# A change to a kernel

A Trainium2 kernel in raw Bass. Each change is traced through the code before it is run; then its result is given, and at the end why.

## The inputs

From the reference program:

~~~python
D_MODEL = 1024
BATCH = 1
SEQ = 1024
DEPTH = 1
DEC_BATCH = 8
DEC_SEQ = 8
PAST_LEN = 256
PAGE_SIZE = 128
ATT_WIDTH = D_MODEL // 2
SSM_WIDTH = D_MODEL - ATT_WIDTH
HEAD_DIM = 64
V_DIM = 2 * HEAD_DIM
N_HEADS = ATT_WIDTH // V_DIM
SSM_GROUP = 16
N_SSM_GROUPS = SSM_WIDTH // SSM_GROUP
SSM_STATE = 64
N_EXPERTS = 16
N_EXPERT_GROUPS = 4
EXPERTS_PER_GROUP = N_EXPERTS // N_EXPERT_GROUPS
TOP_K = 2
D_EXPERT = 512
Q_BLOCK = 128
DN_ALPHA = (2 * DEPTH) ** 0.25
DN_BETA = (8 * DEPTH) ** -0.25
LN_EPS = 1e-5
RMS_EPS = 1e-5
kernel_name = "hymba_s5_diffattn_moe_deepnorm_step"
~~~

The reference program's inputs, by name, type and shape:

~~~text
x_prompt: float32 [1, 1024, 1024]
x_sample: float32 [8, 8, 1024]
cache_k: float32 [1, 20, 128, 4, 128]
cache_v: float32 [1, 20, 128, 4, 128]
state_ssm_re: float32 [1, 8, 32, 64]
state_ssm_im: float32 [1, 8, 32, 64]
page_table: int32 [8, 2]
w_in: float32 [1, 1024, 2048]
w_out: float32 [1, 1024, 1024]
ln1_g: float32 [1, 1024]
ln1_b: float32 [1, 1024]
ln2_g: float32 [1, 1024]
ln2_b: float32 [1, 1024]
lambda_q1: float32 [1, 64]
lambda_k1: float32 [1, 64]
lambda_q2: float32 [1, 64]
lambda_k2: float32 [1, 64]
subln_g: float32 [1, 128]
ssm_lambda_re: float32 [1, 32, 64]
ssm_lambda_im: float32 [1, 32, 64]
ssm_log_dt: float32 [1, 32]
ssm_b_re: float32 [1, 32, 64, 16]
ssm_b_im: float32 [1, 32, 64, 16]
ssm_c_re: float32 [1, 32, 16, 64]
ssm_c_im: float32 [1, 32, 16, 64]
ssm_d: float32 [1, 512]
ssm_w_glu: float32 [1, 512, 512]
ssm_b_glu: float32 [1, 512]
router_w: float32 [1024, 16]
router_bias: float32 [16]
moe_w_gate: float32 [1, 16, 1024, 512]
moe_w_up: float32 [1, 16, 1024, 512]
moe_w_down: float32 [1, 16, 512, 1024]
~~~

## The kernel

This version passes the check below. Parts that the changes do not touch are left out, as marked.

~~~python
from contextlib import ExitStack
import numpy as np
import concourse.bass as bass
from concourse import mybir
F32 = mybir.dt.float32
I32 = mybir.dt.int32
F32R = mybir.dt.float32r
ALU = mybir.AluOpType
ACT = mybir.ActivationFunctionType
AX = mybir.AxisListType
P = 128
D = 1024
KD = D // P
SEQ = 1024
NB_DEC, T_DEC = 8, 8
NS = NB_DEC * T_DEC
N = SEQ + NS
QB = SEQ // P
NBLK = QB + 1
H = 4
DH = 64
W = 512
PAGE = 128
NPG = 2
PAST = NPG * PAGE
# ... lines 26 to 29 left out
G, GC, ST = 32, 16, 64
PR = G // 2
E, EG = 16, 4
# ... lines 33 to 36 left out
ALPHA = 2.0 ** 0.25
LAM_INIT = 0.8 - 0.6
SLOTB = 128
NSB = (2 * N) // SLOTB + E + 3
USED_PAIRS = (2 * N) // SLOTB // 2
WCOLS = KD * FE * 2 + KF * D
GATE_AT, UP_AT, DOWN_AT = 0, KD * FE, 2 * KD * FE
V_AT = NBLK * W
WG_AT = V_AT + 2 * W
SHARE_AT = 2 * NBLK * W
PIECES = ((GATE_AT, UP_AT), (UP_AT, DOWN_AT), (DOWN_AT, WCOLS))
def rows(b):
    return P if b < QB else NS
def semaphores(nc, stage):
    taken = []
    stage.callback(nc.all_engine_barrier, sem_only=True)
    stage.callback(lambda: nc.clear_and_free_semaphores(taken))
    def sem(name):
        taken.append(nc.alloc_semaphore(name))
        return taken[-1]
    return sem
class Chain:
    def __init__(self, eng, sem):
        self.eng, self.sem, self.n = eng, sem, 0
    def __call__(self, ins):
        self.n += 1
        ins.then_inc(self.sem, 1)
        self.eng.wait_ge(self.sem, self.n)
# ... lines 65 to 69 left out
        sem = semaphores(nc, c)
        biases = sb("bias", [P, H - 1, SEQ])
        bias = [s.bias0] + [biases[:, h, :] for h in range(H - 1)]
        S = [[sb(f"S{k}{j}", [P, SEQ]) for j in range(2)] for k in range(2)]
# ... lines 74 to 94 left out
            def _(sp):
                for h in range(H):
                    if h > 0:
                        sp.dma_start(s.qT[h], s.qd[:, h, :]).then_inc(q_in[h], 16)
                        sp.dma_start(bias[h], io["c_bias"][:, h, :]).then_inc(bias_in[h], 16)
                    else:
                        vd = io["new_v_prompt"][0, 0].rearrange("(b p) h d -> p b (h d)", p=P)
                        for k, (a, b) in enumerate(V_PARTS):
                            sp.dma_start(s.v[:, a:b, :], vd[:, a:b, :]).then_inc(v_in[k], 16)
                        sp.dma_start(s.v[0:NS, QB, :], io["new_v_sample"][0].rearrange("b t h d -> (b t) (h d)")) \
                            .then_inc(vs_in, 16)
                sp.dma_start(s.ptab[:, :], io["page_table"].rearrange("(o b) n -> o (b n)", o=1)).then_inc(tab_in, 16)
                sp.wait_ge(tab_in, 16)
                load_pages(sp, io, s, "cache_k", s.kc, k_in)
                sp.dma_start(s.gT[:, :, :, :], s.gd.rearrange("(k p) t n -> p k (t n)", p=P)).then_inc(g_in, 16)
                sp.wait_ge(k_in, 16 * NB_DEC * NPG)
                sp.wait_ge(g_in, 16)
                sp.wait_ge(vs_in, 16)
# ... lines 113 to 146 left out
            def _(pe):
                scores(pe, 0)
                scores(pe, 1)
                for n in range(len(steps)):
                    if n + 2 < len(steps):
                        scores(pe, n + 2)
                    turn(pe, n)
                    if n >= 1:
                        values(pe, n - 1)
                values(pe, len(steps) - 1)
            @block.gpsimd
            def _(pool):
                nc.gpsimd.memset(s.qf[:, :, :], 0.0).then_inc(zeroed, 1)
                nc.gpsimd.memset(s.qm, 0.0).then_inc(zeroed, 1)
                pool.wait_ge(zeroed, 2)
                for h in range(H):
                    if h > 0:
                        pool.wait_ge(q_in[h], 16)
                    for j in range(2):
                        r = slice(DH * j, DH * j + DH)
                        new = s.qT[h][r, SEQ:N].rearrange("p (c e t) -> p e c t", e=2, t=T_DEC)
                        for e in range(2):
                            every = s.qf[r, h, NS * e:NS * (e + 1)].rearrange("p (c x) -> p c x", x=2 * T_DEC)
                            nc.gpsimd.tensor_copy(every[:, :, T_DEC * j:T_DEC * (j + 1)], new[:, e, :, :])
                            nc.gpsimd.tensor_copy(own_columns(s.qm, r, h, e, j), new[:, e, :, :])
# ... lines 172 to 253 left out
def sample(nc, io, s):
    KC = PAST + NS
# ... lines 256 to 258 left out
        sem = semaphores(nc, c)
# ... lines 260 to 264 left out
        sel = sb("sel", [P, 2])
# ... lines 266 to 269 left out
        new = [s.raw[:, V_AT + 2 * KC + NS * k:V_AT + 2 * KC + NS * (k + 1)] for k in range(H)]
# ... lines 271 to 287 left out
            def _(sp):
                sp.dma_start(two[:, :], io["c_two"]).then_inc(m["consts_in"], 16)
                sp.dma_start(sel[:, :], io["c_sel"]).then_inc(m["consts_in"], 16)
                sp.dma_start(bs[:, :, :], io["c_bias_s"]).then_inc(m["consts_in"], 16)
                load_pages(sp, io, s, "cache_v", vc, m["v_in"])
                sp.dma_start(s.wg, io["ssm_w_glu"][0].rearrange("(k p) n -> p k n", p=P)).then_inc(m["glu_in"], 16)
                sp.wait_ge(m["glu_in"], 16)
            @block.gpsimd
            def _(pool):
                for k in range(H):
                    nc.gpsimd.memset(own[k][:, :], 0.0).then_inc(m["zeroed"], 1)
# ... lines 299 to 402 left out
            def _(act):
                def keep_keys(h):
                    for g in range(4):
                        act.wait_ge(m["k_turned"], 4 * h + g + 1)
                        if h >= 2 and g == 0:
                            act.wait_ge(m["scored"], h - 1)
                        nc.scalar.activation(keys_of(h, 2 * g, 2), psK[g][:, :], ACT.Copy).then_inc(m["k_kept"], 1)
                def exp(h):
                    act.wait_ge(m["negated"], h + 1)
                    nc.scalar.activation(Ex[h % 2][:, :], Ex[h % 2][:, :], ACT.Exp, bias=st[:, h, 1:2],
                                         accum_out=st[:, h, 2:3]).then_inc(m["exped"], 1)
                keep_keys(0)
                keep_keys(1)
                exp(0)
                keep_keys(2)
                exp(1)
                keep_keys(3)
                exp(2)
                exp(3)
                for h in range(H):
                    act.wait_ge(m["o_out"], h + 1)
                    if h >= 1:
                        act.wait_ge(m["squared"], h)
                    nc.scalar.activation(sq, s.o[0:NS, QB, h * P:(h + 1) * P], ACT.Square,
                                         accum_out=s.ss[0:NS, QB, h:h + 1]).then_inc(m["squared"], 1)
def own_columns(qm, r, h, e, j):
    at = (h * NB_DEC + e) * NS + j * T_DEC
    step = 2 * (NS + T_DEC)
    return qm[r, at:at + 4 * step].rearrange("p (c x) -> p c x", x=step)[:, :, 0:T_DEC]
MAGIC = 1.5 * 2.0 ** 23
# ... lines 433 to 435 left out
def wide(ap, n):
    return ap.unsqueeze(2).to_broadcast([ap.shape[0], ap.shape[1], n])
def mid(ap, n):
    return ap.unsqueeze(1).to_broadcast([ap.shape[0], n, ap.shape[1]])
QP = 4
NQ = PR // QP
GQ = 2 * QP
QPAR = 4 * QP * GC + 2 * QP * 2 * GC + GQ * GC
RING = 5
# ... lines 445 to 451 left out
def project_scan(nc, io, s):
# ... lines 453 to 468 left out
        return NS if tiles[i][0] in ("us", "vs") else rows(tiles[i][1]) if tiles[i][0] == "kn" else P
# ... lines 470 to 476 left out
    with ExitStack() as c:
        sb = lambda n, sh, dt=F32: c.enter_context(nc.sbuf_tensor(n, sh, dt))
        sem = semaphores(nc, c)
# ... lines 480 to 482 left out
        raw = s.early[:, :].rearrange("p (n w) -> p n w", n=RING)
# ... lines 484 to 486 left out
        place = sb("tables", [P, 4096])
# ... lines 488 to 517 left out
        bank = [c.enter_context(nc.psum_tensor(f"pa{i}", [P, 512], F32)) for i in range(8)]
        X = bank[4:8]
# ... lines 520 to 1106 left out
def mix(nc, io, s):
    spans = [(0, 366), (366, 365), (731, 365)]
    glu = [(k, n) for k in range(W // P) for n in range(3)]
    parts = 1 + W // P
    with ExitStack() as c:
        sb = lambda n, sh, dt=F32: c.enter_context(nc.sbuf_tensor(n, sh, dt))
        sem = semaphores(nc, c)
# ... lines 1114 to 1149 left out
        with nc.Block() as block:
# ... lines 1151 to 1264 left out
            def _(pool):
                nc.gpsimd.memset(nul, 0.0).then_inc(nul_set, 1)
                pool.wait_ge(b_in, 16)
                nc.gpsimd.tensor_scalar(bh[:, :], bh[:, :], 0.5, None, ALU.mult).then_inc(b_halved, 1)
# ... lines 1269 to 1342 left out
            def _(act):
                def keep_o(b):
                    r = rows(b)
                    act.wait_ge(o_turned, b + 1)
                    nc.scalar.activation(s.aT[:, :, b * P:b * P + r],
                                         bk[4 + b % 2][:, :].rearrange("p (h t) -> p h t", h=H)[:, :, 0:r],
                                         ACT.Copy, scale=gcol[:, 0:1]).then_inc(o_kept, 1)
                def high_a(b, p):
                    r = rows(b)
                    hi = ap[b % 2][0]
# ... lines 1353 to 1365 left out
                for i, (k, n) in enumerate(glu):
# ... lines 1367 to 1372 left out
                    if i < NBLK:
                        if i == 0:
                            act.wait_ge(seq, 3)
                        keep_o(i)
                    if i < KD:
                        act.wait_ge(wo_in[i % 2], 16 * (i // 2 + 1))
                        nc.scalar.activation(wo[0][:, i, :], rr[i % 2][:, :], ACT.Copy).then_inc(w_high, 1)
# ... lines 1380 to 1387 left out
                def keep_logits(b):
# ... lines 1389 to 1393 left out
                    nc.scalar.activation(s.lgt[0:r, b, :], bk[6 + b % 2][0:r, 0:E], func, scale=scale).then_inc(l_kept, 1)
                for b in range(NBLK):
# ... lines 1396 to 1401 left out
                    if b == QB:
                        act.wait_ge(l_kept, QB - 1)
# ... lines 1404 to 1407 left out
                    for half in range(2):
                        src = bk[4 + half][:, :].rearrange("p (k t) -> p k t", k=4)[:, :, 0:r]
                        last = nc.scalar.activation(xT[b % 2][:, 4 * half:4 * half + 4, 0:r], src, ACT.Copy)
                    last.then_inc(t_kept, 1)
                keep_logits(NBLK - 1)
WIDE = (NSB + 2) // 2 * 2
FAR = 4096.0
ROW = D + E
def quarter(i, c):
    a, n = PIECES[i][0], (PIECES[i][1] - PIECES[i][0]) // 4
    return slice(a + n * c, a + n * (c + 1))
# ... lines 1419 to 1428 stand in the diff
        keep = sb("keep", [P, E, NBLK])
        same = sb("same", [P, 2 * NBLK, P], F32R)
        hot = sb("hot", [P, 2 * NBLK, WIDE])
        holds = sb("holds", [P, 2 * NBLK, WIDE], F32R)
        padded = sb("padded", [P, NSB + 1])
        pad_row = sb("pad_row", [P, 1])
        place, blk = sb("place", [P, 2, NBLK]), sb("blk", [P, 2, NBLK])
        past = sb("past", [1, NSB + 1, E])
        among = sb("among", [1, E, E])
        far, es, ne, w0 = (sb("r_" + n, [1, E]) for n in "far es ne w0".split())
        top, over, half = (sb("r_" + n, [1, 1]) for n in "top over half".split())
        new, eb, early_on = (sb("r_" + n, [1, NSB + 1]) for n in "new eb early_on".split())
        beat, won = sb("beat", [P, NBLK * EG, 7]), sb("won", [P, NBLK * EG, EG])
        big = lambda n: sb(n, [P, NBLK, E])
        sc, sel, M, gate, slot, lo = (big("r_" + n) for n in "sc sel M gate slot lo".split())
        gs, fg = (sb("r_" + n, [P, NBLK, EG]) for n in "gs fg".split())
        ws, sa, sz = (sb("r_" + n, [P, NBLK]) for n in "ws sa sz".split())
        nb, end, beg = (sb("r_" + n, [P, E]) for n in "nb end beg".split())
        upto, Mt = sb("r_upto", [P, E, NBLK]), sb("r_chosen", [P, E, NBLK])
# ... lines 1448 to 1605 stand in the diff
        whi, wlo = s.whi, sb("wlo", [P, WCOLS], F32R)
        idxc, xg, gathered = s.idxc, s.xg, s.gathered
        xs = [[sb(f"exs{j}{i}", [P, D], F32R) if i + j else s.x_hi for i in range(2)] for j in range(2)]
        hs = [[sb(f"ehs{j}{i}", [P, FE], F32R) for i in range(2)] for j in range(2)]
        yb = [sb(f"eyb{j}", [P, D]) for j in range(2)]
# ... lines 1611 to 1618 left out
        psY = c.enter_context(nc.psum_tensor("psY", [P, D], F32))
        psX = s.psX
        psH = c.enter_context(nc.psum_tensor("psH", [P, FE], F32))
        x_turned, x_kept = s.x_turned, s.x_kept
        (idx_kept, x_split, g_made, gu_made, tanhed, halfway, act_done, h_turned, h_kept, h_split,
         y_made, y_kept) = (sem("ex_" + n) for n in "idx_kept x_split g_made gu_made tanhed halfway "
                            "act_done h_turned h_kept h_split y_made y_kept".split())
        hi_made = [sem(f"ex_hi{i}") for i in range(3)]
        lo_made = [sem(f"ex_lo{i}") for i in range(3)]
        w_in = [sem(f"ex_w{i}") for i in range(2)] + [s.down_in]
        again = sem("ex_again")
        z = [s.raw[:, b * D:(b + 1) * D] for b in range(NBLK)]
        cst, mv = sb("cst", [P, 2, 6]), sb("cmv", [P, NBLK, 5])
        warm = sb("warm", [P, 1])
        mean, var, rstd, part = (mv[:, :, k] for k in range(4))
        all_added, loads_in, cseq, mean_made, act_var, var_ready, rooted, weighted, biased, o_out = (
            sem("co_" + n) for n in "all_added loads_in seq mean act_var var rooted weighted biased o_out".split())
        z_in = [sem(f"co_z{b}") for b in range(NBLK)]
        def over_blocks(eng, block):
            more = eng.value_load(s.more_pairs[0:1, 0:1], min_val=USED_PAIRS - 1, max_val=NSB // 2 - 3)
# ... lines 1639 to 1644 left out
            with eng.Fori(2, NSB // 2 - 2) as bb:
# ... lines 1646 to 1649 left out
            return type(b) is not int or b >= n
        def entry(eng, row, b, lo, hi):
            return eng.value_load(s.wtab[0:1, row, bass.ds(b, 1)], min_val=lo, max_val=hi)
# ... lines 1653 to 1662 stand in the diff
                    for i in range(2):
                        sp.wait_ge(w_in[i], 16 * r)
                        sp.wait_ge(lo_made[i], free)
                        sp.dma_start(s.raw[:, slice(*PIECES[i])], expert_weights(io, e, i)).then_inc(w_in[i], 16)
                sp.wait_ge(l_in, 32)
                for i in range(2):
                    sp.wait_ge(w_in[i], 16 * E)
                sp.wait_ge(loads_in, 1)
                sp.wait_ge(all_added, 1)
                for b in range(NBLK):
                    r = rows(b)
                    sp.dma_start(z[b][0:r, :], s.acc[b * P:b * P + r, :]).then_inc(z_in[b], 16)
                for b in range(NBLK):
                    r = rows(b)
                    sp.wait_ge(biased, b + 1)
                    dst = io["y_prompt"][0, b * P:(b + 1) * P, :] if b < QB else io["y_sample"].rearrange("b t d -> (b t) d")
                    sp.dma_start(dst, z[b][0:r, :]).then_inc(o_out, 16)
# ... lines 1680 to 1685 stand in the diff
                    pool.sem_inc(gather_next, 1)
                    pool.wait_ge(idx_kept, 1)
                    nc.gpsimd.indirect_dma_start(xg[j][:, :], None, s.x1d,
                                                 bass.IndirectOffsetOnAxis(ap=idxc[j][:, 0:1], axis=0)) \
                        .then_inc(gathered[j], 16)
                def add_rows(b, j):
                    if from_block(b, 1):
                        pool.wait_ge(added, 16 * b)
                        pool.sem_inc(gate_next, 1)
                    nc.gpsimd.tensor_copy(gcol[:, :], s.slot_gate[:, bass.ds(b, 1)]).then_inc(slots_kept, 1)
                    nc.gpsimd.tensor_copy(idxs[:, :], s.held[:, bass.ds(b, 1)]).then_inc(slots_kept, 1)
                    pool.wait_ge(slots_kept, 2 * b + 2)
                    pool.wait_ge(y_kept, b + 1)
                    pool.sem_inc(add_next, 1)
                    pool.wait_ge(slots_kept, 2)
# ... lines 1701 to 1706 stand in the diff
                    pool.wait_ge(x_turned, b + 1)
                    nc.gpsimd.tensor_copy(s.slot_gate[:, bass.ds(b, 1)], xg[j][:, bass.ds(D + e, 1)]).then_inc(gate_kept, 1)
# ... lines 1709 to 1715 left out
                pool.wait_ge(gathered[0], 16 * more + 48)
                pool.wait_ge(gathered[1], 16 * more + 32)
# ... lines 1718 to 1723 stand in the diff
                    for k in range(KD):
                        last = pe.transpose(psX[:, k * P:(k + 1) * P], xv[:, k, :], s.ident[:, :])
                    last.then_inc(x_turned, 1)
                def product(out, x, steps, at, wait_for=None):
                    for k in range(steps):
                        if wait_for is not None and k % (steps // 4) == 0:
                            wait_for(k // (steps // 4))
                        hi, lo = (part[:, k * P:(k + 1) * P] for part in x)
                        w_hi, w_lo = (part[:, at(k):at(k) + 512] for part in (whi, wlo))
# ... lines 1733 to 1763 left out
                def block_(b, j, loads):
# ... lines 1765 to 1767 left out
                    if from_block(b, 1):
                        down(b - 1, 1 - j)
# ... lines 1770 to 1780 stand in the diff
                        act.wait_ge(*after)
                    for c in range(4):
                        at = quarter(i, c)
                        nc.scalar.activation(whi[:, at], s.raw[:, at], ACT.Copy).then_inc(hi_made[i], 1)
                def keep_x(b, j):
# ... lines 1786 to 1788 left out
                    nc.scalar.activation(xs[j][0][:, :], psX[:, :], ACT.Copy).then_inc(x_kept, 1)
                def keep_h(b, j):
# ... lines 1791 to 1793 left out
                    nc.scalar.activation(hs[j][0][:, :], psH[:, :], ACT.Copy).then_inc(h_kept, 1)
                def keep_y(b, j):
                    act.wait_ge(y_made, b + 1)
                    act.wait_ge(slots_kept, 2 * b + 2)
                    nc.scalar.activation(yb[j][:, :], psY[:, :], ACT.Copy, scale=gcol[:, 0:1]).then_inc(y_kept, 1)
                def load_down(r):
                    e = act.value_load(s.order[0:1, bass.ds(r, 1)], min_val=0, max_val=E - 1)
# ... lines 1801 to 1806 stand in the diff
                        for c in range(4):
                            at = quarter(i, c)
                            nc.scalar.activation(whi[:, at], s.raw[:, at], ACT.Copy).then_inc(again, 1)
                    act.wait_ge(again, 8)
                    act.wait_ge(w_in[2], 16)
                    load_down(1)
                for i in range(2):
                    act.sem_inc(hi_made[i], 4)
                keep_x(0, 0)
                def block_(b, j, loads):
                    new = entry(act, 2, b + 1, 0, 1)
                    with act.If(new > 0):
                        high(b + 1, 0, (g_made, b + 1))
# ... lines 1820 to 1823 left out
                    if from_block(b, 1):
                        with act.If(entry(act, 3, b - 1, 0, 1) > 0):
                            r, count = entry(act, 0, b - 1, 1, E - 1), entry(act, 1, b - 1, 1, E)
                            act.wait_ge(lo_made[2], 4 * count + 4)
# ... lines 1828 to 1834 left out
                    if from_block(b, 1):
                        new = entry(act, 2, b, 0, 1)
# ... lines 1837 to 1844 left out
                act.sem_inc(loads_in, 1)
# ... lines 1846 to 1857 left out
                for g, some in enumerate(TOGETHER):
                    for b in some:
                        if b in ACT_STATS:
                            act_stats(b)
                    at = slice(some[0], some[-1] + 1)
                    act.wait_ge(var_ready, g + 1)
# ... lines 1864 to 1869 stand in the diff
                        at = quarter(i, c)
                        dve.wait_ge(hi_made[i], before + c + 1)
                        nc.vector.tensor_tensor(wlo[:, at], s.raw[:, at], whi[:, at].bitcast(F32), ALU.subtract) \
                            .then_inc(lo_made[i], 1)
                def low_x(b, j):
                    dve.wait_ge(x_kept, b + 1)
                    nc.vector.tensor_tensor(xs[j][1][:, :], psX[:, :], xs[j][0][:, :].bitcast(F32), ALU.subtract) \
                        .then_inc(x_split, 1)
                for i in range(3):
                    dve.sem_inc(lo_made[i], 4)
                low(0, 0, (0, 1))
                low_x(0, 0)
                low(0, 0, (2, 3))
                low(0, 1)
                def block_(b, j, loads):
                    new = entry(dve, 2, b + 1, 0, 1)
                    with dve.If(new > 0):
# ... lines 1887 to 1902 left out
                    if from_block(b, 1):
                        new = entry(dve, 2, b, 0, 1)
# ... lines 1905 to 1917 left out
                def guard(g):
                    some = TOGETHER[g]
                    at = slice(some[0], some[-1] + 1)
# ... lines 1921 to 1923 left out
                    nc.vector.tensor_scalar(var[:, at], var[:, at], EPS / ALPHA ** 2, None, ALU.add).then_inc(var_ready, 1)
# ... lines 1925 to 1927 left out
                def turn_root(g):
                    some = TOGETHER[g]
                    at = slice(some[0], some[-1] + 1)
                    dve.wait_ge(rooted, g + 1)
                    ch(nc.vector.reciprocal(rstd[:, at], var[:, at]))
                def normalise(b):
                    r = rows(b)
                    zb = z[b][0:r, :]
                    nc.vector.scalar_tensor_tensor(zb, zb, mean[0:r, b:b + 1], s.lg2[0:r, :], ALU.subtract, ALU.mult)                         .then_inc(weighted, 1)
# ... lines 1937 to 1953 left out
def constants():
# ... lines 1955 to 1960 left out
    seq = 2 * (r % NS // (2 * T_DEC)) + r // NS
    past = PAST + t[:, None] - np.arange(PAST)[None, :]
    new = t[:, None] - (np.arange(NS) % T_DEC)[None, :]
    same = seq[:, None] == (np.arange(NS) // T_DEC)[None, :]
# ... lines 1965 to 1967 left out
    sel = np.stack([first, ~first], 1)
    f = lambda a: np.ascontiguousarray(a, dtype=np.float32)
    before = -1.0 * (r[:, None] >= r[None, :])
    tok = np.arange(NBLK)[None, :] * P + r[:, None] + 1
    tok = np.tile(np.where(tok <= N, tok, 0), (1, 2))
# ... lines 1973 to 1977 left out
def layouts(i):
# ... lines 1979 to 1982 left out
    quarter = lambda a: a.reshape(P, NQ, -1)
    parts = {}
    for n in "re", "im":
# ... lines 1986 to 1988 left out
        blk = np.zeros((2, ST, PR, 2, GC), np.float32)
# ... lines 1990 to 1996 left out
    for ch in range(GC):
# ... lines 1998 to 2002 left out
def program(nc, io):
    s = Stage()
    with ExitStack() as c:
# ... lines 2006 to 2008 left out
        s.lgt = sb("lgt", [P, NBLK, E])
        s.slot_gate = sb("slot_gate", [P, NSB + 1])
        s.wtab = sb("wtab", [1, 4, NSB + 1], I32)
        s.order = sb("order", [1, E], I32)
        s.split_by = sb("split_by", [1, E], I32)
        s.held = sb("held", [P, NSB + 2], I32)
        s.more_pairs = sb("more_pairs", [1, 1], I32)
        s.x1d = nc.dram_tensor("x1d", [N + SLOTB, ROW], F32).ap()
# ... lines 2017 to 2021 left out
        with ExitStack() as w:
            with ExitStack() as m:
# ... lines 2024 to 2032 left out
                s.raw = w.enter_context(nc.sbuf_tensor("raw", [P, WCOLS], F32, side="right"))
# ... lines 2034 to 2037 left out
                right = lambda n, sh, dt=F32: w.enter_context(nc.sbuf_tensor(n, sh, dt, side="right"))
                s.rb, s.before = right("rb", [P, E]), right("before", [P, P])
                s.tok, s.count = right("tok", [P, 2 * NBLK]), right("count", [P, P])
                mix(nc, io, s)
                s.idxc = [right(f"idxc{j}", [P, 1], I32) for j in range(2)]
                s.xg = [right(f"xg{j}", [P, ROW]) for j in range(2)]
                gather_sem = semaphores(nc, w)
                s.gathered = [gather_sem(f"gathered{j}") for j in range(2)]
                right("ex_pad", [P, 24])
                s.whi = right("whi", [P, WCOLS], F32R)
                s.x_hi = right("exs00", [P, D], F32R)
                s.psX = w.enter_context(nc.psum_tensor("psX", [P, D], F32))
# ... lines 2050 to 2058 stand in the diff
        others = sb("qT", [P, H - 1, N])
        s.qT = [s.q0] + [others[:, h, :] for h in range(H - 1)]
        s.ptab = sb("ptab", [1, NB_DEC * NPG], I32)
        s.kc = sb("kc", [P, NB_DEC * NPG, W])
        s.qf = sb("qf", [P, H, P])
        s.qm = s.aT[:, :, :].rearrange("p h n -> p (h n)")[:, 0:H * NB_DEC * NS + 3 * NS]
# ... lines 2065 to 2080 left out
    io = {n: nc.dram_tensor("in_" + n, a.shape, mybir.dt.from_np(a.dtype), kind="ExternalInput").ap()
          for n, a in given.items()}
    for n, shape in _OUTS.items():
        io[n] = nc.dram_tensor("out_" + n, shape, F32, kind="ExternalOutput").ap()
# ... lines 2085 to 2091 left out
~~~

## The check

Each version is built for the chip and then run in the instruction-level simulator with its race detector on. The run must end, and the outputs must be finite and agree with the reference within bounds. A version can fail by a data race, a semaphore race, a deadlock, NaN or inf, wrong values, a read of memory that it has not written, or a refusal by the build. The simulator fills memory that was never written with NaN and refuses most reads of bytes that still belong to an earlier tile. The race detector takes semaphore waits and drains, with what follows from them, as order. Queue order serves between TensorE's matmuls and transposes, except in the row-tile case below; on another engine it does not order a compute instruction's write after an earlier compute instruction's read, whatever the distance. It also counts as data races, when nothing orders them, two engines on one PSUM bank and 32-partition quadrant, reads included; two matmuls from different row tiles of one tiling mode into one bank and quadrant; and two Pool instructions in which different Q7 cores both read or both write the same 16 partitions, the cores being counted from each operand's start partition. A wait on an engine's compute instruction covers its earlier compute instructions. Most reads of SBUF or PSUM bytes last written under another tensor's name are refused, padding included.

## Change 1, to the kernel above

~~~diff
--- before.py
+++ after.py
@@ -1419,10 +1419,9 @@
 def keep_busy(pe, s, n):
     for _ in range(n):
         pe.matmul(s.spare[:, :], s.ident[:, :], s.identz[:, :], start=True, stop=True)
-def route(nc, io, s):
+def route(nc, io, s, sem):
     with ExitStack() as c:
         sb = lambda n, sh, dt=F32: c.enter_context(nc.sbuf_tensor(n, sh, dt))
-        sem = semaphores(nc, c)
         rb, before, tok, count = s.rb, s.before, s.tok, s.count
         ones = sb("ones", [P, P])
         edge = sb("edge", [P, 2, 2, 2])
@@ -1448,158 +1447,153 @@
         chosen = Mt[:, :, :].rearrange("p e b -> p b e")
         cnt = c.enter_context(nc.psum_tensor("cnt", [P, 512], F32))
         held = c.enter_context(nc.psum_tensor("ps_held", [P, WIDE], F32))
-        (seq, ordered, ones_set, m_ready, upto_ready, counted, gates_ready, gates_sent, holds_ready,
+        (seq, tabled, ordered, ones_set, m_ready, upto_ready, counted, gates_ready, gates_sent, holds_ready,
          same_ready, placed, held_ready) = (sem("ro_" + n) for n in (
-            "seq ordered ones m_ready upto counted gates_ready gates_sent holds same placed held").split())
+            "seq tabled ordered ones m_ready upto counted gates_ready gates_sent holds same placed held").split())
         parts = [slice(a, a + 6) for a in range(0, 2 * NBLK, 6)]
-        with nc.Block() as block:
-            @block.sync
-            def _(sp):
-                sp.wait_ge(gates_ready, 1)
-                rows_of = s.x1d[0:SEQ, D:ROW].rearrange("(b p) e -> p b e", p=P)
-                sp.dma_start(rows_of, gate[:, 0:QB, :]).then_inc(gates_sent, 16)
-                sp.dma_start(s.x1d[SEQ:N, D:ROW], gate[0:NS, QB, :]).then_inc(gates_sent, 16)
-                sp.wait_ge(gates_sent, 32)
-            @block.scalar
-            def _(act):
-                for i in range(2):
-                    for n in range(4):
-                        at = quarter(i, n)
-                        nc.scalar.activation(s.whi[:, at], s.raw[:, at], ACT.Copy)
-                act.wait_ge(ordered, 1)
-                e = act.value_load(s.order[0:1, 0:1], min_val=0, max_val=E - 1)
-                act.dma_start(s.raw[:, slice(*PIECES[2])], expert_weights(io, e, 2)).then_inc(s.down_in, 16)
-            @block.gpsimd
-            def _(pool):
-                nc.gpsimd.memset(ones[:, :], 1.0).then_inc(ones_set, 1)
-                pool.wait_ge(held_ready, 1)
-                pool.wait_ge(gates_sent, 32)
-                for j in range(2):
-                    nc.gpsimd.indirect_dma_start(s.xg[j][:, :], None, s.x1d,
-                                                 bass.IndirectOffsetOnAxis(ap=s.held[:, j:j + 1], axis=0)) \
-                        .then_inc(s.gathered[j], 16)
-            @block.tensor
-            def _(pe):
-                keep_busy(pe, s, 10)
-                pe.wait_ge(ones_set, 1)
-                pe.wait_ge(m_ready, 1)
-                by_expert = cnt[:, 0:NBLK * E].rearrange("p (e b) -> p e b", e=E)
-                pe.matmul(by_expert, before[:, :], Mt[:, :, :], start=True, stop=False)
-                pe.wait_ge(upto_ready, 1)
-                pe.matmul(by_expert, ones[:, :], upto[:, :, :], start=False, stop=True)
-                pe.matmul(cnt[:, NBLK * E:NBLK * E + E], ones[:, :], upto[:, :, NBLK - 1], start=True, stop=True) \
-                    .then_inc(counted, 1)
-                keep_busy(pe, s, 12)
-                pe.wait_ge(holds_ready, 1)
-                for n, some in enumerate(parts):
-                    pe.wait_ge(same_ready, n + 1)
-                    for i in range(some.start, some.stop):
-                        last = pe.matmul(held[:, :], same[:, i, :], holds[:, i, :], start=(i == 0), stop=(i == 2 * NBLK - 1))
-                last.then_inc(placed, 1)
-                keep_busy(pe, s, 12)
-            @block.vector
-            def _(dve):
-                ch = Chain(dve, seq)
-                ts, tt, stt = nc.vector.tensor_scalar, nc.vector.tensor_tensor, nc.vector.scalar_tensor_tensor
-                A = lambda t: t[:, :, :]
-                def best(out, v, n, most):
-                    d, x = beat[:, 0:n, :], won[:, 0:n, :]
-                    tt(d[:, :, 1:4], v[:, :, 0:3], v[:, :, 1:4], ALU.is_ge)
-                    tt(d[:, :, 5:7], v[:, :, 0:2], v[:, :, 2:4], ALU.is_ge)
-                    tt(d[:, :, 0:1], v[:, :, 0:1], v[:, :, 3:4], ALU.is_lt)
-                    ch(tt(d[:, :, 4:5], v[:, :, 0:1], v[:, :, 3:4], ALU.is_lt))
-                    tt(x[:, :, 0:2], d[:, :, 1:3], d[:, :, 5:7], ALU.add)
-                    ch(tt(x[:, :, 2:4], d[:, :, 3:5], d[:, :, 5:7], ALU.subtract))
-                    ch(tt(x, x, d[:, :, 0:4], ALU.subtract))
-                    least = edge[:, most, :, :].rearrange("p a b -> p (a b)")
-                    ch(tt(out, x, mid(least, n), ALU.is_ge))
-                nc.vector.memset(edge[:, 0, 0, :], 2.0)
-                nc.vector.memset(edge[:, 0, 1, :], 1.0)
-                nc.vector.memset(edge[:, 1, 0, :], 1.0)
-                nc.vector.memset(edge[:, 1, 1, :], 0.0)
-                ch(ts(A(sc), s.lgt[:, :, :], 0.5, 0.5, ALU.mult, ALU.add))
-                ch(tt(A(sel), A(sc), mid(rb[:, :], NBLK), ALU.add))
-                by_group = lambda t: t[:, :, :].rearrange("p b (g e) -> p (b g) e", e=EG)
-                best(by_group(M), by_group(sel), NBLK * EG, 1)
-                ch(tt(A(lo), A(sel), A(M), ALU.mult))
-                nc.vector.memset(keep[:, :, :], 1.0)
-                ch(nc.vector.tensor_reduce(gs[:, :, :].rearrange("p b g -> p (b g)"), by_group(lo), AX.X, ALU.add))
-                best(A(fg), A(gs), NBLK, 0)
-                nc.vector.memset(keep[:, :, 0:1], 0.0)
-                ch(nc.vector.memset(fg[NS:P, QB, :], 0.0))
-                split = lambda t: t.rearrange("p b (g e) -> p b g e", e=EG)
-                ch(tt(split(chosen), split(M[:, :, :]),
-                      fg[:, :, :].unsqueeze(3).to_broadcast([P, NBLK, E // EG, EG]), ALU.mult))
-                dve.sem_inc(m_ready, 1)
-                line = lambda t: t[:, :, :].rearrange("p e b -> p (e b)")
-                nc.vector.tensor_tensor_scan(line(upto), line(keep), line(Mt), 0.0, ALU.mult, ALU.add)                     .then_inc(upto_ready, 1)
-                ch(tt(A(gate), A(sc), chosen, ALU.mult))
-                ch(nc.vector.tensor_reduce(ws[:, :], A(gate), AX.X, ALU.add))
-                ch(nc.vector.memset(ws[NS:P, QB:NBLK], 1.0))
-                ch(ts(ws[:, :], ws[:, :], ALPHA, None, ALU.mult))
-                ch(nc.vector.reciprocal(ws[:, :], ws[:, :]))
-                tt(A(gate), A(gate), wide(ws[:, :], E), ALU.mult).then_inc(gates_ready, 1)
-                ts(pad_row[:, :], tok[:, 0:1], float(N), None, ALU.add)
-                dve.wait_ge(counted, 1)
-                slot_in = cnt[:, 0:NBLK * E].rearrange("p (e b) -> p b e", e=E)
-                ch(ts(nb[:, :], cnt[:, NBLK * E:NBLK * E + E], 1.0 / SLOTB, (SLOTB - 1.0) / SLOTB - 0.5 + 0.5 / SLOTB,
-                      ALU.mult, ALU.add))
-                ch(ts(nb[:, :], nb[:, :], MAGIC, None, ALU.add))
-                ch(ts(nb[:, :], nb[:, :], MAGIC, None, ALU.subtract))
-                ch(nc.vector.tensor_tensor_scan(end[:, :], ones[:, 0:E], nb[:, :], 0.0, ALU.mult, ALU.add))
-                ch(tt(beg[:, :], end[:, :], nb[:, :], ALU.subtract))
-                ch(stt(A(slot), mid(beg[:, :], NBLK), float(SLOTB), slot_in, ALU.mult, ALU.add))
-                ch(tt(A(lo), A(slot), chosen, ALU.mult))
-                nc.vector.tensor_reduce(sa[:, :], A(lo), AX.X, ALU.add)
-                ch(nc.vector.tensor_reduce(sz[:, :], A(lo), AX.X, ALU.max))
-                ch(tt(sa[:, :], sa[:, :], sz[:, :], ALU.subtract))
-                ts(blk[:, 0, :], sa[:, :], 1.0 / SLOTB, 0.5 / SLOTB - 0.5, ALU.mult, ALU.add)
-                ch(ts(blk[:, 1, :], sz[:, :], 1.0 / SLOTB, 0.5 / SLOTB - 0.5, ALU.mult, ALU.add))
-                ch(ts(A(blk), A(blk), MAGIC, None, ALU.add))
-                ch(ts(A(blk), A(blk), MAGIC, None, ALU.subtract))
-                stt(place[:, 0, :], blk[:, 0, :], -float(SLOTB), sa[:, :], ALU.mult, ALU.add)
-                ch(stt(place[:, 1, :], blk[:, 1, :], -float(SLOTB), sz[:, :], ALU.mult, ALU.add))
-                flat = lambda t: t[:, :, :].rearrange("p k b -> p (k b)")
-                ch(tt(A(hot), mid(count[:, 0:WIDE], 2 * NBLK), wide(flat(blk), WIDE), ALU.is_equal))
-                tt(A(holds), A(hot), wide(tok[:, :], WIDE), ALU.mult).then_inc(holds_ready, 1)
-                for some in parts:
-                    tt(same[:, some, :], mid(count[:, :], some.stop - some.start), wide(flat(place)[:, some], P),
-                       ALU.is_equal).then_inc(same_ready, 1)
-                dve.wait_ge(placed, 1)
-                ch(ts(padded[:, :], held[:, 0:NSB + 1], 0.0, pad_row[:, 0:1], ALU.is_equal, ALU.mult))
-                stt(s.held[:, 0:NSB + 1], held[:, 0:NSB + 1], -1.0, padded[:, :], ALU.add, ALU.add).then_inc(held_ready, 1)
-                ch(ts(ne[:, :], nb[0:1, :], 0.0, None, ALU.is_gt))
-                ts(far[:, :], ne[:, :], -FAR, FAR, ALU.mult, ALU.add)
-                nc.vector.tensor_reduce(top[:, :], ne[:, :], AX.X, ALU.add)
-                ch(nc.vector.tensor_tensor_scan(w0[:, :], ones[0:1, 0:E], ne[:, :], 0.0, ALU.mult, ALU.add))
-                tt(far[:, :], far[:, :], end[0:1, :], ALU.add)
-                ch(ts(w0[:, :], w0[:, :], ne[:, 0:1], None, ALU.subtract))
-                tt(A(past), wide(count[0:1, 0:NSB + 1], E), mid(far[:, :], NSB + 1), ALU.is_ge)
-                ch(tt(among[:, :, :], wide(count[0:1, 0:E], E), mid(w0[:, :], E), ALU.is_gt))
-                nc.vector.tensor_reduce(eb[:, :], A(past), AX.X, ALU.add)
-                ts(over[:, :], top[:, :], 1.0, None, ALU.add)
-                ch(nc.vector.tensor_reduce(es[:, :], among[:, :, :], AX.X, ALU.add))
-                ch(ts(eb[:, :], eb[:, :], 1.0, top[:, :], ALU.add, ALU.min))
-                ts(s.order[:, :], es[:, :], E - 1.0, None, ALU.min).then_inc(ordered, 1)
-                nc.vector.tensor_copy(s.wtab[:, 1, :], eb[:, :])
-                ts(s.wtab[:, 0, :], eb[:, :], 1.0, ne[:, 0:1], ALU.add, ALU.subtract)
-                nc.vector.memset(new[:, 0:1], 1.0)
-                ts(early_on[:, :], eb[:, :], top[:, :], None, ALU.is_lt)
-                ts(half[:, :], end[0:1, E - 1:E], 0.5, -0.25, ALU.mult, ALU.add)
-                ch(tt(new[:, 1:], eb[:, 1:], eb[:, 0:NSB], ALU.subtract))
-                nc.vector.tensor_copy(s.wtab[:, 2, :], new[:, :])
-                ts(es[:, :], count[0:1, 0:E], ne[:, 0:1], over[:, 0:1], ALU.add, ALU.min)
-                tt(s.wtab[:, 3, :], new[:, :], early_on[:, :], ALU.mult)
-                ch(ts(half[:, :], half[:, :], MAGIC, None, ALU.add))
-                ts(s.split_by[:, :], es[:, :], 4.0, None, ALU.mult)
-                ch(ts(half[:, :], half[:, :], MAGIC, None, ALU.subtract))
-                ch(ts(s.more_pairs[:, 0:1], half[:, :], 1.0, None, ALU.subtract))
+        def sync(sp):
+            sp.wait_ge(gates_ready, 1)
+            rows_of = s.x1d[0:SEQ, D:ROW].rearrange("(b p) e -> p b e", p=P)
+            sp.dma_start(rows_of, gate[:, 0:QB, :]).then_inc(gates_sent, 16)
+            sp.dma_start(s.x1d[SEQ:N, D:ROW], gate[0:NS, QB, :]).then_inc(gates_sent, 16)
+            sp.wait_ge(gates_sent, 32)
+        def scalar(act):
+            for i in range(2):
+                for n in range(4):
+                    at = quarter(i, n)
+                    nc.scalar.activation(s.whi[:, at], s.raw[:, at], ACT.Copy)
+            act.wait_ge(ordered, 1)
+            e = act.value_load(s.order[0:1, 0:1], min_val=0, max_val=E - 1)
+            act.dma_start(s.raw[:, slice(*PIECES[2])], expert_weights(io, e, 2)).then_inc(s.down_in, 16)
+        def gpsimd(pool):
+            nc.gpsimd.memset(ones[:, :], 1.0).then_inc(ones_set, 1)
+            pool.wait_ge(held_ready, 1)
+            pool.wait_ge(gates_sent, 32)
+            for j in range(2):
+                nc.gpsimd.indirect_dma_start(s.xg[j][:, :], None, s.x1d,
+                                             bass.IndirectOffsetOnAxis(ap=s.held[:, j:j + 1], axis=0)) \
+                    .then_inc(s.gathered[j], 16)
+        def tensor(pe):
+            keep_busy(pe, s, 10)
+            pe.wait_ge(ones_set, 1)
+            pe.wait_ge(m_ready, 1)
+            by_expert = cnt[:, 0:NBLK * E].rearrange("p (e b) -> p e b", e=E)
+            pe.matmul(by_expert, before[:, :], Mt[:, :, :], start=True, stop=False)
+            pe.wait_ge(upto_ready, 1)
+            pe.matmul(by_expert, ones[:, :], upto[:, :, :], start=False, stop=True)
+            pe.matmul(cnt[:, NBLK * E:NBLK * E + E], ones[:, :], upto[:, :, NBLK - 1], start=True, stop=True) \
+                .then_inc(counted, 1)
+            keep_busy(pe, s, 12)
+            pe.wait_ge(holds_ready, 1)
+            for n, some in enumerate(parts):
+                pe.wait_ge(same_ready, n + 1)
+                for i in range(some.start, some.stop):
+                    last = pe.matmul(held[:, :], same[:, i, :], holds[:, i, :], start=(i == 0), stop=(i == 2 * NBLK - 1))
+            last.then_inc(placed, 1)
+            keep_busy(pe, s, 12)
+        def vector(dve):
+            ch = Chain(dve, seq)
+            ts, tt, stt = nc.vector.tensor_scalar, nc.vector.tensor_tensor, nc.vector.scalar_tensor_tensor
+            A = lambda t: t[:, :, :]
+            def best(out, v, n, most):
+                d, x = beat[:, 0:n, :], won[:, 0:n, :]
+                tt(d[:, :, 1:4], v[:, :, 0:3], v[:, :, 1:4], ALU.is_ge)
+                tt(d[:, :, 5:7], v[:, :, 0:2], v[:, :, 2:4], ALU.is_ge)
+                tt(d[:, :, 0:1], v[:, :, 0:1], v[:, :, 3:4], ALU.is_lt)
+                ch(tt(d[:, :, 4:5], v[:, :, 0:1], v[:, :, 3:4], ALU.is_lt))
+                tt(x[:, :, 0:2], d[:, :, 1:3], d[:, :, 5:7], ALU.add)
+                ch(tt(x[:, :, 2:4], d[:, :, 3:5], d[:, :, 5:7], ALU.subtract))
+                ch(tt(x, x, d[:, :, 0:4], ALU.subtract))
+                least = edge[:, most, :, :].rearrange("p a b -> p (a b)")
+                ch(tt(out, x, mid(least, n), ALU.is_ge))
+            nc.vector.memset(edge[:, 0, 0, :], 2.0)
+            nc.vector.memset(edge[:, 0, 1, :], 1.0)
+            nc.vector.memset(edge[:, 1, 0, :], 1.0)
+            nc.vector.memset(edge[:, 1, 1, :], 0.0)
+            ch(ts(A(sc), s.lgt[:, :, :], 0.5, 0.5, ALU.mult, ALU.add))
+            ch(tt(A(sel), A(sc), mid(rb[:, :], NBLK), ALU.add))
+            by_group = lambda t: t[:, :, :].rearrange("p b (g e) -> p (b g) e", e=EG)
+            best(by_group(M), by_group(sel), NBLK * EG, 1)
+            ch(tt(A(lo), A(sel), A(M), ALU.mult))
+            nc.vector.memset(keep[:, :, :], 1.0)
+            ch(nc.vector.tensor_reduce(gs[:, :, :].rearrange("p b g -> p (b g)"), by_group(lo), AX.X, ALU.add))
+            best(A(fg), A(gs), NBLK, 0)
+            nc.vector.memset(keep[:, :, 0:1], 0.0)
+            ch(nc.vector.memset(fg[NS:P, QB, :], 0.0))
+            split = lambda t: t.rearrange("p b (g e) -> p b g e", e=EG)
+            ch(tt(split(chosen), split(M[:, :, :]),
+                  fg[:, :, :].unsqueeze(3).to_broadcast([P, NBLK, E // EG, EG]), ALU.mult))
+            dve.sem_inc(m_ready, 1)
+            line = lambda t: t[:, :, :].rearrange("p e b -> p (e b)")
+            nc.vector.tensor_tensor_scan(line(upto), line(keep), line(Mt), 0.0, ALU.mult, ALU.add)                     .then_inc(upto_ready, 1)
+            ch(tt(A(gate), A(sc), chosen, ALU.mult))
+            ch(nc.vector.tensor_reduce(ws[:, :], A(gate), AX.X, ALU.add))
+            ch(nc.vector.memset(ws[NS:P, QB:NBLK], 1.0))
+            ch(ts(ws[:, :], ws[:, :], ALPHA, None, ALU.mult))
+            ch(nc.vector.reciprocal(ws[:, :], ws[:, :]))
+            tt(A(gate), A(gate), wide(ws[:, :], E), ALU.mult).then_inc(gates_ready, 1)
+            ts(pad_row[:, :], tok[:, 0:1], float(N), None, ALU.add)
+            dve.wait_ge(counted, 1)
+            slot_in = cnt[:, 0:NBLK * E].rearrange("p (e b) -> p b e", e=E)
+            ch(ts(nb[:, :], cnt[:, NBLK * E:NBLK * E + E], 1.0 / SLOTB, (SLOTB - 1.0) / SLOTB - 0.5 + 0.5 / SLOTB,
+                  ALU.mult, ALU.add))
+            ch(ts(nb[:, :], nb[:, :], MAGIC, None, ALU.add))
+            ch(ts(nb[:, :], nb[:, :], MAGIC, None, ALU.subtract))
+            ch(nc.vector.tensor_tensor_scan(end[:, :], ones[:, 0:E], nb[:, :], 0.0, ALU.mult, ALU.add))
+            ch(tt(beg[:, :], end[:, :], nb[:, :], ALU.subtract))
+            ch(stt(A(slot), mid(beg[:, :], NBLK), float(SLOTB), slot_in, ALU.mult, ALU.add))
+            ch(tt(A(lo), A(slot), chosen, ALU.mult))
+            nc.vector.tensor_reduce(sa[:, :], A(lo), AX.X, ALU.add)
+            ch(nc.vector.tensor_reduce(sz[:, :], A(lo), AX.X, ALU.max))
+            ch(tt(sa[:, :], sa[:, :], sz[:, :], ALU.subtract))
+            ts(blk[:, 0, :], sa[:, :], 1.0 / SLOTB, 0.5 / SLOTB - 0.5, ALU.mult, ALU.add)
+            ch(ts(blk[:, 1, :], sz[:, :], 1.0 / SLOTB, 0.5 / SLOTB - 0.5, ALU.mult, ALU.add))
+            ch(ts(A(blk), A(blk), MAGIC, None, ALU.add))
+            ch(ts(A(blk), A(blk), MAGIC, None, ALU.subtract))
+            stt(place[:, 0, :], blk[:, 0, :], -float(SLOTB), sa[:, :], ALU.mult, ALU.add)
+            ch(stt(place[:, 1, :], blk[:, 1, :], -float(SLOTB), sz[:, :], ALU.mult, ALU.add))
+            flat = lambda t: t[:, :, :].rearrange("p k b -> p (k b)")
+            ch(tt(A(hot), mid(count[:, 0:WIDE], 2 * NBLK), wide(flat(blk), WIDE), ALU.is_equal))
+            tt(A(holds), A(hot), wide(tok[:, :], WIDE), ALU.mult).then_inc(holds_ready, 1)
+            for some in parts:
+                tt(same[:, some, :], mid(count[:, :], some.stop - some.start), wide(flat(place)[:, some], P),
+                   ALU.is_equal).then_inc(same_ready, 1)
+            dve.wait_ge(placed, 1)
+            ch(ts(padded[:, :], held[:, 0:NSB + 1], 0.0, pad_row[:, 0:1], ALU.is_equal, ALU.mult))
+            stt(s.held[:, 0:NSB + 1], held[:, 0:NSB + 1], -1.0, padded[:, :], ALU.add, ALU.add).then_inc(held_ready, 1)
+            ch(ts(ne[:, :], nb[0:1, :], 0.0, None, ALU.is_gt))
+            ts(far[:, :], ne[:, :], -FAR, FAR, ALU.mult, ALU.add)
+            nc.vector.tensor_reduce(top[:, :], ne[:, :], AX.X, ALU.add)
+            ch(nc.vector.tensor_tensor_scan(w0[:, :], ones[0:1, 0:E], ne[:, :], 0.0, ALU.mult, ALU.add))
+            tt(far[:, :], far[:, :], end[0:1, :], ALU.add)
+            ch(ts(w0[:, :], w0[:, :], ne[:, 0:1], None, ALU.subtract))
+            tt(A(past), wide(count[0:1, 0:NSB + 1], E), mid(far[:, :], NSB + 1), ALU.is_ge)
+            ch(tt(among[:, :, :], wide(count[0:1, 0:E], E), mid(w0[:, :], E), ALU.is_gt))
+            nc.vector.tensor_reduce(eb[:, :], A(past), AX.X, ALU.add)
+            ts(over[:, :], top[:, :], 1.0, None, ALU.add)
+            ch(nc.vector.tensor_reduce(es[:, :], among[:, :, :], AX.X, ALU.add))
+            ch(ts(eb[:, :], eb[:, :], 1.0, top[:, :], ALU.add, ALU.min))
+            ts(s.order[:, :], es[:, :], E - 1.0, None, ALU.min).then_inc(ordered, 1)
+            nc.vector.tensor_copy(s.wtab[:, 1, :], eb[:, :])
+            ts(s.wtab[:, 0, :], eb[:, :], 1.0, ne[:, 0:1], ALU.add, ALU.subtract)
+            nc.vector.memset(new[:, 0:1], 1.0)
+            ts(early_on[:, :], eb[:, :], top[:, :], None, ALU.is_lt)
+            ts(half[:, :], end[0:1, E - 1:E], 0.5, -0.25, ALU.mult, ALU.add)
+            ch(tt(new[:, 1:], eb[:, 1:], eb[:, 0:NSB], ALU.subtract))
+            nc.vector.tensor_copy(s.wtab[:, 2, :], new[:, :])
+            ts(es[:, :], count[0:1, 0:E], ne[:, 0:1], over[:, 0:1], ALU.add, ALU.min)
+            tt(s.wtab[:, 3, :], new[:, :], early_on[:, :], ALU.mult)
+            ch(ts(half[:, :], half[:, :], MAGIC, None, ALU.add))
+            ts(s.split_by[:, :], es[:, :], 4.0, None, ALU.mult)
+            ch(ts(half[:, :], half[:, :], MAGIC, None, ALU.subtract))
+            ts(s.more_pairs[:, 0:1], half[:, :], 1.0, None, ALU.subtract).then_inc(tabled, 1)
+        return gates_sent, tabled, (sync, scalar, gpsimd, tensor, vector)
 TOGETHER = ((0,), (1,), (2, 3), (4, 5), (6, 7, 8))
 ACT_STATS = (2, 3, 4, 5, 6, 7)
 def expert_weights(io, e, i):
     v = io[("moe_w_gate", "moe_w_up", "moe_w_down")[i]][0].rearrange("e (p k) f -> e p (k f)", p=P)
     return v[bass.ds(e, 1), :, :].rearrange("o p n -> p (o n)")
-def experts(nc, io, s):
+def experts(nc, io, s, gates_sent, tabled, slots_of):
     with ExitStack() as c:
         sb = lambda n, sh, dt=F32: c.enter_context(nc.sbuf_tensor(n, sh, dt))
         sem = semaphores(nc, c)
@@ -1653,10 +1647,12 @@
         with nc.Block() as block:
             @block.sync
             def _(sp):
+                slots_of[0](sp)
                 for i in range(2):
                     sp.sem_inc(w_in[i], 16)
                 sp.dma_start(s.lg2[:, :], io["ln2_g"].to_broadcast([P, D])).then_inc(l_in, 16)
                 sp.dma_start(s.lb2[:, :], io["ln2_b"].to_broadcast([P, D])).then_inc(l_in, 16)
+                sp.wait_ge(tabled, 1)
                 with sp.Fori(1, E) as r:
                     e = sp.value_load(s.order[0:1, bass.ds(r, 1)], min_val=0, max_val=E - 1)
                     free = sp.value_load(s.split_by[0:1, bass.ds(r, 1)], min_val=4, max_val=4 * E + 4)
@@ -1680,6 +1676,7 @@
                 sp.wait_ge(o_out, 16 * NBLK)
             @block.gpsimd
             def _(pool):
+                slots_of[2](pool)
                 def gather(b, j):
                     nc.gpsimd.tensor_copy(idxc[j][:, :], s.held[:, bass.ds(b, 1)]).then_inc(idx_kept, 1)
                     pool.wait_ge(idx_kept, b + 1)
@@ -1701,6 +1698,7 @@
                     nc.gpsimd.indirect_dma_start(s.acc, bass.IndirectOffsetOnAxis(ap=idxs[:, 0:1], axis=0),
                                                  yb[j][:, :], None, compute_op=ALU.add).then_inc(added, 16)
                 pool.sem_inc(idx_kept, 2)
+                pool.wait_ge(tabled, 1)
                 def block_(b, j, loads):
                     r = entry(pool, 1, b, 1, E)
                     e = pool.value_load(s.order[0:1, bass.ds(r - 1, 1)], min_val=0, max_val=E - 1)
@@ -1718,6 +1716,7 @@
                 pool.sem_inc(all_added, 1)
             @block.tensor
             def _(pe):
+                slots_of[3](pe)
                 def turn_x(b, j, loads):
                     pe.wait_ge(gathered[j], 16 * loads)
                     xv = xg[j][:, 0:D].rearrange("t (p k) -> t k p", k=KD)
@@ -1770,11 +1769,13 @@
                     turn_h(b, j)
                 keep_busy(pe, s, 3)
                 turn_x(0, 0, 1)
+                pe.wait_ge(tabled, 1)
                 keep_busy(pe, s, 3)
                 more = over_blocks(pe, block_)
                 down(2 * more + 2, 0)
             @block.scalar
             def _(act):
+                slots_of[1](act)
                 def high(b, i, after=None):
                     act.wait_ge(w_in[i], 16 * entry(act, 0, b, 1, E))
                     if after is not None:
@@ -1801,6 +1802,7 @@
                     act.dma_start(s.raw[:, slice(*PIECES[2])], expert_weights(io, e, 2)).then_inc(w_in[2], 16)
                 for i in range(3):
                     act.sem_inc(hi_made[i], 4)
+                act.wait_ge(tabled, 1)
                 with act.If(entry(act, 0, 0, 1, E) > 1):
                     for i in range(2):
                         act.wait_ge(w_in[i], 32)
@@ -1864,6 +1866,9 @@
                     nc.scalar.activation(var[:, at], var[:, at], ACT.Sqrt).then_inc(rooted, 1)
             @block.vector
             def _(dve):
+                slots_of[4](dve)
+                dve.wait_ge(gates_sent, 32)
+                dve.wait_ge(tabled, 1)
                 def low(b, i, chunks=range(4)):
                     before = 4 * entry(dve, 1, b, 1, E)
                     for c in chunks:
@@ -2050,9 +2055,9 @@
                 s.spare = w.enter_context(nc.psum_tensor("spare", [P, 2 * P], F32))
                 s.down_in = gather_sem("down_in")
                 s.x_turned, s.x_kept = gather_sem("x_turned"), gather_sem("x_kept")
-                route(nc, io, s)
+                slots = route(nc, io, s, gather_sem)
             s.lg2, s.lb2 = sb("lg2", [P, D]), sb("lb2", [P, D])
-            experts(nc, io, s)
+            experts(nc, io, s, *slots)
 def attention(nc, io, s):
     with ExitStack() as c:
         sb = lambda n, sh, dt=F32: c.enter_context(nc.sbuf_tensor(n, sh, dt))
~~~

### Trace

1. The hunks in order.
   - `route` takes `sem` from its caller. Its own `semaphores(nc, c)` goes, and with it the barrier and clear at its end.
   - A semaphore `tabled` is added.
   - The `nc.Block()` goes. The five bodies become closures, returned after the `with ExitStack()` closes.
   - The last write, `s.more_pairs`, now increments `tabled` instead of running through `ch`.
   - `experts` takes `gates_sent, tabled, slots_of`.
   - SP runs `slots_of[0]` and waits on `tabled` after the `lg2`/`lb2` loads. Pool, PE, ACT and DVE run their closures first and wait on `tabled` later. DVE also waits on `gates_sent`.
   - `program` passes `gather_sem`, which lives on `w`.

2. The removed end of block ordered these things: DVE tables before their readers, the `gate` DMA before reuse of its bytes, PE reads of `same`/`holds` before reuse, ACT's eight unincremented copies into `s.whi`, and those copies' reads of `s.raw`. Each needs a replacement.

3. Tables. `tabled` sits on the last DVE instruction, and a wait on it covers the earlier ones: `order`, `wtab`, `split_by`, `more_pairs`. SP waits before `value_load(s.order...)`. Pool waits before `entry(pool, 1, ...)`. PE waits before `over_blocks`. ACT waits before `entry(act, 0, 0, 1, E)`. ACT's earlier load of `order[0:1, 0:1]` has `ordered`. All five are closed.

4. Aliased SBUF. Route's tensors are freed before `wlo`, `xs`, `hs`, `yb` and others are allocated, so they can share bytes while the closures still run. The first DVE write to `wlo` follows `gates_sent >= 32` and `tabled >= 1`. PE's reads of `Mt` and `upto` precede `counted`, and those of `same` and `holds` precede `placed`. DVE waited for both. Pool's memset of `ones` is covered through `ones_set` and `counted`. `wlo` is ordered after every route access.

5. Could ACT's or Pool's early writes hit `gate` while its DMA reads it? Pool waited for `gates_sent` itself. ACT's `keep_x` needs `x_turned`, which needs `gathered`, which Pool issues only after `gates_sent >= 32`. Its first destination, `s.x_hi`, is a right-side tensor anyway.

6. The `lg2`/`lb2` loads go out before SP's `tabled` wait, while DVE may still work in route's tensors. These 8 KiB start where the freed `m` stack began, and route's tensors began above whatever `m` holds. The lines allocating `m`'s tensors are left out, so an overlap cannot be decided.

7. PSUM. `psX` takes two banks and `spare` one. `cnt` and `held` take one each, and their space passes to tensors of `experts`. Before `tabled`, PE writes only `psX` and `spare`. Products come after it, when DVE's reads of `cnt` and `held` are complete.

8. Semaphores. The `ro_` ones are never cleared between route and experts and each is used once. `gates_sent` ends at 32 and `tabled` at 1. The extra live semaphores number 13 (12 `ro_` before plus `tabled`), small against the 256 on the core, of which some are reserved. No two increments of one wait conflict here.

9. ACT's copies. `scalar` issues, for i = 0, 1 and n = 0..3, `nc.scalar.activation(s.whi[:, at], s.raw[:, at], ACT.Copy)` with no `then_inc`. It then does `act.wait_ge(ordered, 1)`, a `value_load` and a DMA start. `ordered` comes from DVE and says nothing of ACT's completion.

10. What announces these copies to DVE? In the experts body ACT runs `act.sem_inc(hi_made[i], 4)` for three pieces, waits on `tabled`, and takes an `If` on `entry(act, 0, 0, 1, E) > 1`. That is false when expert 0 has tokens: row 0 is `eb + 1 - ne[0]` = 1 + 1 - 1 = 1. Then it runs `act.sem_inc(hi_made[i], 4)` for i = 0, 1, so `hi_made[0]` is 8.

11. DVE's first use is `low(0, 0, (0, 1))`, with `before = 4 * entry(dve, 1, 0, ...)` = 4. Chunk 0 waits for `hi_made[0] >= 5` and chunk 1 for 6. Both are met by the bare `sem_inc`, not by an increment on a copy. DVE then reads `whi[:, at]`, which ACT's copy wrote.

12. Does a bare `sem_inc` stand for completion of earlier ACT work? The Trainium skill's PSUM page says a sequencer-only instruction waits for prior instructions to be dispatched, not completed, and that the increment belongs on the producing instruction or on a drain. The printed bodies hold no drain between the copies and the increments. Elsewhere the printed code completes work first: `dve.sem_inc(m_ready, 1)` follows a `ch(...)` that waited, and `pool.sem_inc(add_next, 1)` follows `slots_kept` waits.

13. Another path from the copies to DVE? DVE's waits before `low` are on `counted`, `placed`, `gates_sent`, `tabled` and its chain; none derives from an ACT instruction. The first ACT completion increment on this path is `x_kept` in `keep_x(0, 0)`. A wait on it would cover the copies, but DVE takes it in `low_x`, after chunks 0 and 1. Chunks 2 and 3 and `low(0, 1)` are therefore covered; the first two are not. If expert 0 is empty, `again >= 8` completes the copies on ACT, but that is the rare case.

14. Knock-on: `low(0, 0, (0, 1))` is a read after write on `whi` columns of quarters 0 and 1, across engines. SP's refill of `s.raw` for r = 1 waits for `lo_made[0]` up to its last chunk, after `x_kept`, so that access is covered.

15. Weighing. No deadlock appears: every `tabled` waiter follows its own closure, and DVE's closure needs only PE, Pool and its own progress. The strongest finding is the lost completion of the `whi` copies before DVE's first two `low` chunks. In time the copies end long before `tabled`, so values would likely be right, but a detector counting only waits and drains sees no order. The remaining doubts are whether `value_load` or `If` carries a drain, and the undecided `lg2` overlap, itself a race if present. A data race on `s.whi` is the forecast.

Verdict before the run: it fails with a data race (chance of passing: 27 in 100).

### Result

The version failed with a data race.

~~~text
RaceCondition: Single-core race (core 0)
READ(whi) without proper synchronization with prior op WRITE(whi) which is Activation instruction #472, but this READ is only synchronized with Activation instructions through #471.
Prior Instruction I-9184 : ACT Activation out=[dt.float32r@whi_set:[[12288, 128], [1, 1024]]] in=[dt.float32@raw_set:[[12288, 128], [1, 1024]], 0, 1, 0] func=ActivationFunctionType.Copy 
Current Instruction I-10539 : DVE TensorTensor wait:S[ex_hi0]>=R[DVE_tmp_10536] out=[dt.float32r@wlo_set:[[12288, 128], [1, 1024]]] in=[dt.float32@raw_set:[[12288, 128], [1, 1024]], dt.float32@whi_set:[[12288, 128], [1, 1024]]] op=AluOpType.subtract  update:S[ex_lo0]++1
~~~

## Trying a fix

Step 11, with step 12's reason: DVE I-10539 waits only on `ex_hi0`, raised bare, and subtracts `whi` columns 0 to 1023, which ACT I-9184 (#472) wrote unincremented. Counting all eight copies before `tabled` also covers the empty-expert-0 refill of `s.raw`, which bare `lo_made` increments admit.

~~~diff
--- before.py
+++ after.py
@@ -1451,4 +1451,5 @@
          same_ready, placed, held_ready) = (sem("ro_" + n) for n in (
             "seq tabled ordered ones m_ready upto counted gates_ready gates_sent holds same placed held").split())
+        copied = sem("ro_copied")
         parts = [slice(a, a + 6) for a in range(0, 2 * NBLK, 6)]
         def sync(sp):
@@ -1462,5 +1463,5 @@
                 for n in range(4):
                     at = quarter(i, n)
-                    nc.scalar.activation(s.whi[:, at], s.raw[:, at], ACT.Copy)
+                    nc.scalar.activation(s.whi[:, at], s.raw[:, at], ACT.Copy).then_inc(copied, 1)
             act.wait_ge(ordered, 1)
             e = act.value_load(s.order[0:1, 0:1], min_val=0, max_val=E - 1)
@@ -1587,4 +1588,5 @@
             ts(s.split_by[:, :], es[:, :], 4.0, None, ALU.mult)
             ch(ts(half[:, :], half[:, :], MAGIC, None, ALU.subtract))
+            dve.wait_ge(copied, 8)
             ts(s.more_pairs[:, 0:1], half[:, :], 1.0, None, ALU.subtract).then_inc(tabled, 1)
         return gates_sent, tabled, (sync, scalar, gpsimd, tensor, vector)
~~~

DVE waits for all eight completed copies before it raises `tabled`, so its subtractions, and every engine that waits on `tabled`, come after them. ACT issues the copies before it needs `ordered`, so no cycle arises, and one more semaphore fits. The remaining risk is a second race that this one hid: the early `lg2` and `lb2` loads over bytes of `route`, or an early write in a left-out line. That leaves the odds moderately good. Chance of passing: 66 in 100.

The patched version passed the check.

The run confirms that counting the eight copies removes the race; the patched version was not run on a chip. The patch cures the fault. The last table write and every `tabled` waiter now follow the copies. A `copied` wait in `experts`, before DVE's bare `lo_made` increments, would order the same accesses; it was not run. The message prints no column offset. The empty-expert refill rests on left-out `count` values and was not tested alone.

## Why change 1 failed

The rule that decides the case is on the Trainium skill's PSUM page: a sequencer increment follows dispatch, not completion. Before the change, the end of `route`'s block, with the barrier at the end of its scope, ordered the copies ahead of `experts`.

On a chip the order is likewise missing. The copies were issued before ACT's wait on `ordered`, so they have likely finished by then. Actual harm is unclear and not run.

The trace in hindsight. Steps 9 to 13 decided it.

Step 14, "so that access is covered", holds only if expert 0 has tokens. If it is empty, `split_by` can be 4 (its `min_val`; `count`'s values are left out), which `dve.sem_inc(lo_made[i], 4)` meets alone. SP's refill of `raw` was then unordered with ACT's first copies. In the patched version SP's wait on `tabled` covers it.

Step 7, "PE writes only `psX` and `spare`", is true of the experts body; the closure also writes `cnt` and `held`.

Step 5 rests on `keep_x`'s left-out wait. Step 6's `lg2` placement stands unchanged in the patched version, so the simulator has no objection there.

To carry over. When a change removes a block-end barrier, list each access before it whose bytes are used again, whether or not its instruction has an increment, and find the completion wait that its later readers and writers rest on. A threshold met by a bare `sem_inc` on the writer's queue does not order the write, unless that queue first waited for the write's completion or drained.
